# A change to a kernel

A Trainium2 kernel in raw Bass for eight cores. Each change is traced through the code before it is run; then its result is given, and at the end why.

## The inputs

From the reference program:

~~~python
D_MODEL = 1024
BATCH = 8
SEQ = 2048
DEPTH = 2
N_MIXERS = 2
N_CONV_LAYERS = (DEPTH + 1) // 2
N_ATTN_LAYERS = DEPTH // 2
CONV_WIDTH = 31
N_HEADS = 8
HEAD_DIM = D_MODEL // N_HEADS
MOBA_BLOCK = 256
MOBA_TOPK = 3
Q_CHUNK = 64
N_GROUPS = 4
EXPERTS_PER_GROUP = 4
N_EXPERTS = N_GROUPS * EXPERTS_PER_GROUP
EXPERT_HIDDEN = 512
EXPERT_TOPK = 2
PLE_DIM = 256
EPS = 1e-6
NEG_INF = -1e30
kernel_name = 'hybrid_conformer_moba_hmoe'
def setup_inputs(seed: int = 0) -> dict:
    key = jax.random.key(seed)
    ks = jax.random.split(key, 26)
    def nrm(k, shape, scale):
        return jax.random.normal(k, shape, jnp.float32) * scale
    def gain(k, shape):
        return 1.0 + 0.05 * jax.random.normal(k, shape, jnp.float32)
    D = D_MODEL
    return {
        'x': nrm(ks[0], (BATCH, SEQ, D), 1.0),
        'p': nrm(ks[1], (DEPTH, BATCH, SEQ, PLE_DIM), 1.0),
        'g_mix': gain(ks[2], (DEPTH, D)),
        'g_ffn': gain(ks[3], (DEPTH, D)),
        'g_ple': gain(ks[4], (DEPTH, D)),
        'conv_w_pw1': nrm(ks[5], (N_CONV_LAYERS, D, 2 * D), D ** -0.5),
        'conv_b_pw1': nrm(ks[6], (N_CONV_LAYERS, 2 * D), 0.02),
        'conv_w_dw': nrm(ks[7], (N_CONV_LAYERS, CONV_WIDTH, D), CONV_WIDTH ** -0.5),
        'conv_b_dw': nrm(ks[8], (N_CONV_LAYERS, D), 0.02),
        'conv_ln_g': gain(ks[9], (N_CONV_LAYERS, D)),
        'conv_ln_b': nrm(ks[10], (N_CONV_LAYERS, D), 0.02),
        'conv_w_pw2': nrm(ks[11], (N_CONV_LAYERS, D, D), D ** -0.5),
        'conv_b_pw2': nrm(ks[12], (N_CONV_LAYERS, D), 0.02),
        'attn_w_qkv': nrm(ks[13], (N_ATTN_LAYERS, D, 3 * D), D ** -0.5),
        'attn_q_gain': gain(ks[14], (N_ATTN_LAYERS, HEAD_DIM)),
        'attn_k_gain': gain(ks[15], (N_ATTN_LAYERS, HEAD_DIM)),
        'attn_w_o': nrm(ks[16], (N_ATTN_LAYERS, D, D), D ** -0.5),
        'moe_w_group': nrm(ks[17], (DEPTH, D, N_GROUPS), D ** -0.5),
        'moe_b_group': nrm(ks[18], (DEPTH, N_GROUPS), 0.01),
        'moe_w_router': nrm(ks[19], (DEPTH, N_GROUPS, D, EXPERTS_PER_GROUP), D ** -0.5),
        'moe_b_router': nrm(ks[20], (DEPTH, N_GROUPS, EXPERTS_PER_GROUP), 0.01),
        'moe_w_gate': nrm(ks[21], (DEPTH, N_EXPERTS, D, EXPERT_HIDDEN), D ** -0.5),
        'moe_w_up': nrm(ks[22], (DEPTH, N_EXPERTS, D, EXPERT_HIDDEN), D ** -0.5),
        'moe_w_down': nrm(ks[23], (DEPTH, N_EXPERTS, EXPERT_HIDDEN, D), EXPERT_HIDDEN ** -0.5),
        'ple_w_gate': nrm(ks[24], (DEPTH, D, D), D ** -0.5),
        'ple_w_proj': nrm(ks[25], (DEPTH, PLE_DIM, D), PLE_DIM ** -0.5),
    }
~~~

## The kernel

This version passes the check below. Parts that the changes do not touch are left out, as marked.

~~~python
from contextlib import ExitStack
import numpy as np
import concourse.bass as bass
import concourse.mybir as mybir
from concourse.bass_utils import run_bass_kernel_spmd
F32 = mybir.dt.float32
BF16 = mybir.dt.bfloat16
I32 = mybir.dt.int32
ESZ = {F32: 4, BF16: 2, I32: 4}
AF = mybir.ActivationFunctionType
ALU = mybir.AluOpType
AX = mybir.AxisListType
D = 1024
S_LEN = 2048
NC8 = 8
NTT = 4
TT = 512
HALO = 30
CAP = 384
XROWS = CAP + 128
NBR = 3
NSP = 2
NROW = 16 * XROWS + 128 * (NSP + 1)
NA = CAP // 128
IX1 = 16 * CAP
NIDX = IX1 + 16 * 128 + 128
PAGE = 4096
SB0 = 16512
SB1 = 229344
NOV = 10
NIN = 4096
NH = 8
HD = 128
NE = 16
EH = 512
PLE = 256
EPS = 1e-6
NCORES = 8
class Sched:
    def __init__(self, nc, ctx):
        self.nc = nc
        self.ctx = ctx
        self.eng = {'pe': nc.tensor, 'act': nc.scalar, 'dve': nc.vector, 'pool': nc.gpsimd, 'sp': nc.sync}
        self.sem = {}
        self.cnt = {}
        self.nsem = 0
        for e in ['pe', 'act', 'dve', 'pool']:
            self._new_sem(e)
        self.seen = {e: {} for e in self.eng}
        self.W = {}
        self.R = {}
        self.pend = {e: [] for e in self.eng}
        self.dma_sems = []
        self.dma_cnt = []
        self.dma_rr = {'hw': 0, 'sw': 0}
        self.dma_pool = {'hw': list(range(0, 8)), 'sw': list(range(8, 32))}
        for i in range(32):
            self.dma_sems.append(ctx.enter_context(nc.semaphore(f"dq{i}")))
# ... lines 59 to 63 left out
        self.nm = 0
    def alloc(self, name, shape, dt, c, top=False):
        n = ESZ[dt]
        for d in shape[1:]:
# ... lines 68 to 85 left out
    def release(self, a, b):
        hs = sorted(self.holes + [(a, b)])
        out = []
        for (x, y) in hs:
            if out and out[-1][1] == x:
                out[-1] = (out[-1][0], y)
            else:
                out.append((x, y))
        self.holes = out
    def _new_sem(self, e):
        self.nsem += 1
        self.sem[e] = self.ctx.enter_context(self.nc.semaphore(f"s_{e}_{self.nsem}"))
        self.cnt[e] = 0
    def regions(self, ap):
# ... lines 100 to 111 left out
        npart = dims[0][1]
        fd = sorted([(abs(s), n) for (s, n) in dims[1:] if n > 1 and s != 0], reverse=True)
        def expand(ds, base, budget):
            if not ds:
# ... lines 116 to 129 left out
        for (a, b) in expand(fd, f0, 32):
            a, b = a * es, b * es
            if base is None:
                out.append((name, p0, p0 + npart, a, b))
                continue
            a += base
            b += base
# ... lines 137 to 142 left out
    def _ov(a, r):
        return a[0] < r[2] and r[1] < a[1] and a[2] < r[4] and r[3] < a[3]
    def _collect(self, engine, ins, outs):
        toks = []
        rin = [r for a in ins for r in ([a] if isinstance(a, tuple) else self.regions(a))]
        rout = [r for a in outs for r in ([a] if isinstance(a, tuple) else self.regions(a))]
        same = engine == 'pe'
        for r in rin:
# ... lines 151 to 178 left out
    def _record(self, tok, rin, rout):
# ... lines 180 to 186 left out
        for r in rout:
# ... lines 188 to 193 left out
            if rl:
                rl[:] = [x for x in rl if not (x[0] >= r[1] and x[1] <= r[2] and x[2] >= r[3] and x[3] <= r[4])]
    def op(self, engine, fn, ins=(), outs=(), inc=True):
        toks, rin, rout = self._collect(engine, ins, outs)
        self._wait(engine, toks)
        ins_obj = fn(self.eng[engine])
        self.nops += 1
        if inc:
            if self.cnt[engine] >= 30000:
                self._new_sem(engine)
            self.cnt[engine] += 1
            ins_obj.then_inc(self.sem[engine], 1)
            tok = (self.sem[engine], self.cnt[engine], engine)
            for (pi, po) in self.pend[engine]:
                self._record(tok, pi, po)
            self.pend[engine] = []
            self._record(tok, rin, rout)
            return tok
        else:
            self.pend[engine].append((rin, rout))
            return None
    def dma(self, queue, out, in_, ins=(), outs=(), out_idx=None, in_idx=None, elem=0, **kw):
        kind = 'sw' if queue == 'pool' else 'hw'
        ind = out_idx is not None or in_idx is not None
        lst = self.dma_pool[kind]
        i = lst[self.dma_rr[kind] % len(lst)]
        self.dma_rr[kind] += 1
        sem = self.dma_sems[i]
        toks, rin, rout = self._collect('dma', [in_] + [a for a in (out_idx, in_idx) if a is not None] + list(ins),
                                        [out] + list(outs))
        if self.dma_cnt[i] > 0:
            toks.append((sem, self.dma_cnt[i], 'dma'))
        self._wait(queue, toks)
        if ind:
            ins_obj = self.eng[queue].indirect_dma_start(
                out, bass.IndirectOffsetOnAxis(out_idx, 0) if out_idx is not None else None,
                in_, bass.IndirectOffsetOnAxis(in_idx, 0) if in_idx is not None else None,
                element_offset=elem)
        else:
            ins_obj = self.eng[queue].dma_start(out=out, in_=in_, **kw)
        self.dma_cnt[i] += 16
        ins_obj.then_inc(sem, 16)
        tok = (sem, self.dma_cnt[i], 'dma')
        self._record(tok, rin, rout)
        return tok
    def wait_tok(self, engine, tok):
        self._wait(engine, [tok])
    def mm(self, out, lhsT, rhs, start, stop, inc=None, **kw):
        inc = True
        return self.op('pe', lambda e: e.matmul(out, lhsT=lhsT, rhs=rhs, start=start, stop=stop, **kw),
                       ins=[lhsT, rhs], outs=[out], inc=inc)
    def transpose(self, out, in_, ident):
        return self.op('pe', lambda e: e.transpose(out, in_, ident), ins=[in_, ident], outs=[out])
    def act(self, out, in_, func, bias=None, scale=None, eng='act'):
        ins = [in_]
        kw = {}
        if bias is not None:
            kw['bias'] = bias
            if not isinstance(bias, (int, float)):
                ins.append(bias)
        if scale is not None:
            kw['scale'] = scale
            if not isinstance(scale, (int, float)):
                ins.append(scale)
        return self.op('act', lambda e: e.activation(out=out, in_=in_, func=func, **kw), ins=ins, outs=[out])
    def tt(self, eng, out, in0, in1, op):
        return self.op(eng, lambda e: e.tensor_tensor(out=out, in0=in0, in1=in1, op=op), ins=[in0, in1], outs=[out])
    def ts(self, eng, out, in0, s1, op0, s2=None, op1=None):
        ins = [in0]
        if not isinstance(s1, (int, float)):
            ins.append(s1)
        if s2 is not None and not isinstance(s2, (int, float)):
            ins.append(s2)
        if op1 is None:
            return self.op(eng, lambda e: e.tensor_scalar(out=out, in0=in0, scalar1=s1, scalar2=None, op0=op0),
                           ins=ins, outs=[out])
        return self.op(eng, lambda e: e.tensor_scalar(out=out, in0=in0, scalar1=s1, scalar2=s2, op0=op0, op1=op1),
                       ins=ins, outs=[out])
    def stt(self, out, in0, scalar, in1, op0, op1):
        ins = [in0, in1]
        if not isinstance(scalar, (int, float)):
            ins.append(scalar)
        return self.op('dve', lambda e: e.scalar_tensor_tensor(out=out, in0=in0, scalar=scalar, in1=in1, op0=op0, op1=op1),
                       ins=ins, outs=[out])
    def copy(self, eng, out, in_):
        if eng == 'act':
            return self.op('act', lambda e: e.copy(out=out, in_=in_), ins=[in_], outs=[out])
        return self.op(eng, lambda e: e.tensor_copy(out=out, in_=in_), ins=[in_], outs=[out])
    def recip(self, out, in_):
        return self.op('dve', lambda e: e.reciprocal(out=out, in_=in_), ins=[in_], outs=[out])
    def reduce(self, out, in_, op):
        return self.op('dve', lambda e: e.tensor_reduce(out=out, in_=in_, axis=AX.X, op=op), ins=[in_], outs=[out])
    def memset(self, eng, ap, val):
        return self.op(eng, lambda e: e.memset(ap, val), ins=[], outs=[ap])
class Packer:
    def __init__(self):
        self.cols = []
        self.off = {}
        self.n = 0
    def add(self, name, arr):
        arr = np.ascontiguousarray(arr, dtype=np.float32)
        assert arr.shape[0] == 128, (name, arr.shape)
        arr = arr.reshape(128, -1)
        self.off[name] = self.n
        self.n += arr.shape[1]
        self.cols.append(arr)
    def build(self):
        return np.ascontiguousarray(np.concatenate(self.cols, axis=1))
def feat_cols(v):
    v = np.asarray(v, dtype=np.float32)
    return v.reshape(-1, 128).T
def prm_layout():
    off = {}
    n = 0
    for name, w in [('g_mix', 16), ('g_ffn', 16), ('g_ple', 16), ('b_pw1', 16), ('b_dwP', 32),
                    ('ln_gP', 32), ('ln_bP', 32), ('b_pw2', 8), ('q_gain', 1), ('k_gain', 1),
                    ('wr0', 160), ('wr1', 160), ('rb0', 20), ('rb1', 20)]:
        off[name] = n
        n += w
    return off, n
def pack_params(inp):
# ... lines 315 to 319 left out
    for nm, key in (('b_dwP', 'conv_b_dw'), ('ln_gP', 'conv_ln_g'), ('ln_bP', 'conv_ln_b')):
        pk.add(nm, np.tile(np.asarray(inp[key][0], dtype=np.float32).reshape(32, 32).T, (4, 1)))
# ... lines 322 to 329 left out
    for l in range(2):
        b = np.concatenate([np.asarray(inp['moe_b_group'][l], dtype=np.float32).reshape(4),
                            np.asarray(inp['moe_b_router'][l], dtype=np.float32).reshape(16)])
        pk.add(f'rb{l}', np.tile(b[None, :], (128, 1)))
# ... lines 334 to 337 left out
def pack_conv(inp):
    wdw = np.asarray(inp['conv_w_dw'][0], dtype=np.float32).reshape(31, 32, 32)
    wsh = np.zeros((4, 32, 32, 9, 4), dtype=np.float32)
    for i in range(4):
        for v in range(9):
            for j in range(4):
                k = 4 * v + i - j - 2
                if 0 <= k <= 30:
                    wsh[i, :, :, v, j] = wdw[k].T
    p = np.arange(128)
    blk = (p[:, None] // 32 == p[None, :] // 32).astype(np.float32)
    m32 = (p[:, None] % 32 == p[None, :] % 32).astype(np.float32)
    return np.ascontiguousarray(np.concatenate([wsh.reshape(128, 32 * 36), blk, m32], axis=1))
def cst_layout():
    off = {}
    n = 0
    for name, w in [('ident', 128), ('tri', 128), ('ab', 8 * 17), ('negm', 64), ('id9', 9), ('colv', 16),
                    ('ecol', 16), ('eid', 16), ('desc', 4), ('ovi', NOV), ('pid', 1)]:
        off[name] = n
        n += w
    return off, n
def make_consts():
    pk = Packer()
    pk.add('ident', np.eye(128, dtype=np.float32))
    p = np.arange(128)[:, None]
    f = np.arange(128)[None, :]
    pk.add('tri', (f >= p).astype(np.float32))
    slopes = np.array([2.0 ** (-(i + 1)) for i in range(8)], dtype=np.float64)
    ab = np.zeros((128, 8, 17), dtype=np.float64)
    for h in range(8):
        for d in range(17):
            ab[:, h, d] = slopes[h] * (np.arange(128) - 128.0 * (d - 1))
    pk.add('ab', ab.reshape(128, 136))
    negm = np.zeros((128, 8, 8), dtype=np.float32)
    for i8 in range(8):
        j = (8 + i8) // 2
        for n in range(8):
            if n >= j:
                negm[:, i8, n] = -1e30
    pk.add('negm', negm.reshape(128, 64))
    id9 = np.zeros((128, 9))
    id9[np.arange(8), np.arange(8)] = 1.0
    pk.add('id9', id9)
    colv = np.zeros((128, 8, 2))
    for h in range(8):
        colv[32 + h, h, :] = 1.0
        colv[64, h, 1] = 128.0 * slopes[h]
    pk.add('colv', colv.reshape(128, 16))
    one = np.ones((128, 1))
    pk.add('ecol', one * (np.arange(16)[None, :] * CAP - 1.0))
    pk.add('eid', one * np.arange(16)[None, :])
    pk.add('desc', one * np.array([[4.0, 3.0, 2.0, 1.0]]))
    pk.add('ovi', one * np.arange(NOV)[None, :])
    pk.add('pid', np.arange(128)[:, None])
    arr = pk.build()
    off, n = cst_layout()
    assert off == pk.off and n == arr.shape[1]
    return arr
def make_rh0():
    slopes = np.array([2.0 ** (-(i + 1)) for i in range(8)])
    rh0 = np.zeros((72, S_LEN), dtype=np.float32)
    rh0[32:40] = -slopes[:, None] * (np.arange(S_LEN) % 256)[None, :]
    rh0[64] = 1.0
    return rh0
def build_program(phases=('A', 'B0', 'C0', 'D', 'B1', 'C1'), debug=False):
    nc = bass.Bass("TRN2", target_bir_lowering=False)
    PO, NPRM = prm_layout()
    CO, NCST = cst_layout()
    def din(name, shape):
        return nc.dram_tensor(name, list(shape), F32, kind="ExternalInput").ap()
    xP = din("xP", [128, NTT, NC8, TT])
    pT = din("pT", [2, PLE, S_LEN])
    prm_d = din("prm", [128, NPRM])
    cst_d = din("cst", [128, NCST])
    cva_d = din("cva", [128, 32 * 36 + 256])
    rh0_d = din("rh0", [72, S_LEN])
    w_pw1 = din("w_pw1", [NC8, 128, 2 * D])
    w_pw2 = din("w_pw2", [128, NC8, D])
    w_qkv = din("w_qkv", [NH, 128, 3 * D])
    w_o = din("w_o", [128, NC8, D])
    w_moe = din("w_moe", [2, NE, 128, 3 * NIN])
    w16 = [nc.dram_tensor(f"w16_{l}", [NE, 128, 3 * NIN], BF16, kind="Internal").ap() for l in range(2)]
    xnd = nc.dram_tensor("xnd", [S_LEN, D], BF16, kind="Internal").ap()
    idxd = nc.dram_tensor("idxd", [NIDX, 1], I32, kind="Internal").ap()
    gpd = nc.dram_tensor("gpd", [NC8, 128, 4, TT], BF16, kind="Internal").ap()
    ysd = nc.dram_tensor("ysd", [NROW, D], F32, kind="Internal").ap()
    w_pg = din("w_pg", [2, 128, NC8, D])
    w_pp = din("w_pp", [2, PLE, D])
    yT = nc.dram_tensor("yT", [D, S_LEN], F32, kind="ExternalOutput").ap()
    dbg = nc.dram_tensor("dbg", [128, 8192], F32, kind="ExternalOutput").ap() if debug else None
    with ExitStack() as ctx:
        S = Sched(nc, ctx)
        def sb(name, shape, dt, c=ctx):
            return S.alloc(name, shape, dt, c)
        h = sb("h", [128, NC8, S_LEN], F32)
        xg = [None]
        slots = sb("slots", [128, 16, 2], I32)
        nov_all = sb("nov_all", [128, 2, 3], I32)
        def w_rows_of(l):
            return (w16[l] if l else w_moe[l]).rearrange("e p (a n) -> (e p a) n", n=2048)
        wcomb = sb("wcomb", [128, 2, 16], F32)
        prm = sb("prm_s", [128, NPRM], F32)
        cst = sb("cst_s", [128, NCST], F32)
        ones_bf = sb("ones_bf", [128, 128], BF16)
        tri_bf = sb("tri_bf", [128, 128], BF16)
# ... lines 443 to 446 left out
        PS = [ctx.enter_context(nc.psum_tensor(f"ps{i}", [128, 512], F32)) for i in range(8)]
        ps_rr = [0]
        ps_set = [list(range(8))]
        def next_ps():
            lst = ps_set[0]
            b = lst[ps_rr[0] % len(lst)]
            ps_rr[0] += 1
            return PS[b]
        ident = cst[:, CO['ident']:CO['ident'] + 128]
        def xn(c, lo, n):
            return xg[0][:, c, lo:lo + n]
        def P(name, j=0, n=1):
            return prm[:, PO[name] + j:PO[name] + j + n]
        S.dma('sp', cst[:], cst_d)
        S.dma('sp', prm[:], prm_d)
        x_toks = []
# ... lines 463 to 469 left out
        def pump(n):
            for _ in range(n):
                l, e, j = casts.pop(0)
                if len(cast_toks) >= 2:
                    S.wait_tok('pool', cast_toks[-2])
                cast_toks.append(S.dma('pool', w16[l][e, :, j * NIN:(j + 1) * NIN].rearrange("p (a n) -> p a n", n=2048),
                      w_moe[l, e, :, j * NIN:(j + 1) * NIN].rearrange("p (a n) -> p a n", n=2048),
                      outs=[("w16", 0, 1, (l * NE + e) * 3 + j, (l * NE + e) * 3 + j + 1)]))
        S.osem = ctx.enter_context(nc.semaphore("osem"))
        S.ocur = sb("ocur", [128, 8], I32)
        S.ocf = sb("ocf", [128, 8], F32)
        S.octr = sb("octr", [128, 1], F32)[:]
        S.owc = sb("owc", [128, 4], F32)
# ... lines 483 to 486 left out
        S.memset('dve', ones_bf[:], 1.0)
        S.copy('dve', tri_bf[:], cst[:, CO['tri']:CO['tri'] + 128])
        S.copy('dve', idb[:], ident)
        for i in range(16):
            S.ts('dve', tokid[:, i:i + 1], cst[:, CO['pid']:CO['pid'] + 1], float(i * 128), ALU.add)
        def tts(tt):
            return slice(tt * TT, (tt + 1) * TT)
        dbg_toks = []
        def dump(ap, col):
            if dbg is None:
                return
            np_, n = ap.shape[0], ap.shape[1]
            dbg_toks.append(S.dma('sp', dbg[0:np_, col:col + n], ap))
        def rms_tile(tt, gname, gl, out_fn):
            ps = next_ps()
            for c in range(NC8):
                S.act(sq[:, c % 2, :], h[:, c, tts(tt)], AF.Square)
                S.mm(ps[:], ones_bf[:], sq[:, c % 2, :], start=(c == 0), stop=(c == NC8 - 1))
            S.act(rt[:], ps[:], AF.Ln, bias=EPS, scale=1.0 / D)
            S.act(rstd[:], rt[:], AF.Exp, scale=-0.5)
            for c in range(NC8):
                S.stt(out_fn(c), h[:, c, tts(tt)], P(gname, gl * 8 + c), rstd[:], ALU.mult, ALU.mult)
        def barrier():
            toks = []
            for e in ['pe', 'act', 'dve', 'pool']:
                if S.cnt[e] > 0:
                    toks.append((S.sem[e], S.cnt[e], e))
            for i, sem in enumerate(S.dma_sems):
                if S.dma_cnt[i] > 0:
                    toks.append((sem, S.dma_cnt[i], 'dma'))
            for e in ['pe', 'act', 'dve', 'pool', 'sp']:
                S._wait(e, toks)
        def phase_A(pc):
            NG = 32
            GW = 8 + TT
            pb_ = ExitStack()
            if True:
                xg[0] = sb('xgA', [128, NC8, S_LEN], BF16, pc)
                gc = sb("gc", [128, NG, GW], BF16, pb_)
# ... lines 526 to 532 left out
                def load_w1(c):
                    S.dma('pool', w1[:, c % 4].rearrange("p q k n -> p (q k n)"), w_pw1[c])
# ... lines 535 to 547 left out
                def zero(n):
                    for _ in range(min(n, len(zj))):
                        j = zj.pop(0)
                        S.dma('sp', ysd[j * 128:(j + 1) * 128, :].rearrange("p (a n) -> p a n", n=512),
                              zt[:].unsqueeze(1).to_broadcast([128, 2, 512]), outs=[("ysdz", 0, 1, j, j + 1)])
                S.dma('sp', idxd.rearrange("(p a) o -> p (a o)", p=128), zi[:], outs=[("idx", 0, 1, 0, 100)])
                def build(c):
                    S.tt('dve', dg[:, c % 2], m32.unsqueeze(1).to_broadcast([128, 36, 4, 32]),
                         cva[:, c * 144:(c + 1) * 144].rearrange("p (a j) -> p a j", j=4).unsqueeze(3).to_broadcast([128, 36, 4, 32]),
                         ALU.mult)
# ... lines 558 to 560 left out
                def pw1(c, tt):
                    pa = next_ps()
                    pg = next_ps()
                    for k in range(NC8):
                        S.mm(pa[:], w1[:, c % 4, 0, k, :], xn(k, tt * TT, TT), k == 0, k == NC8 - 1)
                    for k in range(NC8):
                        S.mm(pg[:], w1[:, c % 4, 1, k, :], xn(k, tt * TT, TT), k == 0, k == NC8 - 1)
                    S.act(sg[:, tt % 2, :], pg[:], AF.Sigmoid, bias=P('b_pw1', 8 + c))
                    S.stt(gp[:, c % 3, :, tt * 128:(tt + 1) * 128].rearrange("p i u -> p u i"),
                          pa[:].rearrange("p (u i) -> p u i", i=4), P('b_pw1', c),
                          sg[:, tt % 2, :].rearrange("p (u i) -> p u i", i=4), ALU.add, ALU.mult)
                def regroup(c):
                    S.dma('sp', gpd[c], gp[:, c % 3], outs=[("gpd", 0, 1, c, c + 1)])
                    for i in range(4):
                        S.dma('sp', gc[32 * i:32 * i + 32, 4 * c:4 * c + 4, 8:GW],
                              gpd[c].rearrange("(g c) i u -> i c g u", c=32)[i], ins=[("gpd", 0, 1, c, c + 1)])
                    if c + 4 < NC8:
                        load_w1(c + 4)
                def stats(g):
                    S.mm(P1[:], blk[:], gc[:, g, 8:GW], g == 0, g == NG - 1)
                    S.mm(P2[:], blk[:], sq[:, g % 2, :], g == 0, g == NG - 1)
                def conv(c):
                    for gg in range(4):
                        g = 4 * c + gg
                        ps = next_ps()
                        for v in range(9):
                            S.mm(ps[:], dg[:, c % 2, gg * 9 + v].rearrange("p j c -> p (j c)"), gc[:, g, v:v + TT],
                                 v == 0, v == 8)
                        S.act(gc[:, g, 8:GW], ps[:], AF.Identity, bias=P('b_dwP', g))
                        S.act(sq[:, g % 2, :], gc[:, g, 8:GW], AF.Square)
                        if g:
                            stats(g - 1)
# ... lines 593 to 637 left out
                def pw2(tt):
                    for co in range(NC8):
                        ps = next_ps()
                        for k in range(NC8):
                            y = yx[:, k, :].rearrange("p (i u) -> p i u", i=4)[:, :, tt * 128:(tt + 1) * 128]
                            S.mm(ps[:].rearrange("p (i u) -> p i u", i=4), w2[:, k, co * 128:(co + 1) * 128], y,
                                 k == 0, k == NC8 - 1)
                        hv = h[:, co, tts(tt)].rearrange("p (u i) -> p i u", i=4)
                        S.stt(hv, ps[:].rearrange("p (i u) -> p i u", i=4), P('b_pw2', co), hv, ALU.add, ALU.add)
                return pw2
        def phase_B(l, tile_fn, prev):
            EC = CO['ecol']
            with ExitStack() as pc:
# ... lines 651 to 662 left out
                def load_w(e):
                    for j in range(3):
                        if l:
                            S.dma('sp', ring[e % NBR][:, j * NIN:(j + 1) * NIN], w16[l][e, :, j * NIN:(j + 1) * NIN],
                                  ins=[("w16", 0, 1, (l * NE + e) * 3 + j, (l * NE + e) * 3 + j + 1)])
                        else:
                            S.dma('pool', ring[e % NBR][:, j * NIN:(j + 1) * NIN].rearrange("p (a n) -> p a n", n=2048),
                                  w_moe[l, e, :, j * NIN:(j + 1) * NIN].rearrange("p (a n) -> p a n", n=2048))
                def load_ov(e):
                    for j in range(6):
                        S.dma('pool', ring[e % NBR][:, j * 2048:(j + 1) * 2048], w_rows_of(l),
                              in_idx=ov0[:, 2 + j, e - NE:e - NE + 1],
                              ins=[("w16", 0, 1, l * NE * 3, (l + 1) * NE * 3)])
# ... lines 676 to 687 left out
                def T(name, shape):
                    return sb(f"{name}_{l}", shape, F32, rc)
                NB = 12
                lb2 = T("r_lb", [128, 16, 20])
                R = {}
# ... lines 693 to 732 left out
                def bc(ap, n):
                    return ap.unsqueeze(2).to_broadcast([128, ap.shape[1], n])
                def first_of(t, tq, mq, nt):
                    S.tt('dve', tq[:], t, desc.unsqueeze(1).to_broadcast([128, nt, 4]), ALU.mult)
                    S.reduce(mq[:], tq[:], ALU.max)
                    S.tt('dve', t, tq[:], bc(mq[:], 4), ALU.is_equal)
                def xnorm(tt):
                    for c in range(NC8):
                        S.stt(xnb[:, tt % 2, c, :], h[:, c, tts(tt)], P('g_ffn', l * 8 + c), rstd[:], ALU.mult, ALU.mult)
                def rows(tt):
                    for i4 in range(4):
                        i = tt * 4 + i4
                        pb = next_ps()[:].bitcast(BF16)
                        for c in range(NC8):
                            S.transpose(pb[:, c * 128:(c + 1) * 128], xnb[:, tt % 2, c, i4 * 128:(i4 + 1) * 128], idb[:])
                        S.copy('act', xrow[:, i % 3, :], pb)
                        S.dma('sp', xnd[i * 128:(i + 1) * 128, :], xrow[:, i % 3, :], outs=[("xnd", 0, 1, i, i + 1)])
# ... lines 750 to 765 left out
                def back(t0, nt):
                    T1 = slice(t0, t0 + nt)
                    V = {k_: v_[:, 0:nt] for k_, v_ in R.items()}
# ... lines 769 to 844 left out
                def wts(t0, nt):
                    T1 = slice(t0, t0 + nt)
                    fl = "p t g e -> p t (g e)"
                    V = {k_: v_[:, 0:nt] for k_, v_ in R.items()}
# ... lines 849 to 863 left out
                def load_xs():
                    for q in range(NSP):
                        S.dma('pool', xs[:, q:q + 1], idxd, in_idx=ov0[:, 0, q:q + 1], ins=[("idx", 0, 1, 0, 51)])
# ... lines 867 to 960 left out
                NEX = NE + NSP
                tiles_of = [CAP // 128] * NE + [1] * NSP
                def load_x(e):
                    for a in range(tiles_of[e]):
                        S.dma('pool', xt[:, e % 2, a, :], xnd,
                              in_idx=xi[:, e * NA + a:e * NA + a + 1] if e < NE else xs[:, e - NE:e - NE + 1],
                              ins=[("xnd", 0, 1, 0, 16)])
                def trans(e, b):
                    for a in range(tiles_of[e]):
                        pb = next_ps()[:].bitcast(BF16)
                        for c in range(NC8):
                            S.transpose(pb[:, c * 128:(c + 1) * 128], xt[:, b, a, c * 128:(c + 1) * 128], idb2[:])
                        S.copy('act' if a == 1 else 'dve', xT_[:, b, :, a * 128:(a + 1) * 128],
                               pb.rearrange("p (c t) -> p c t", t=128))
                def wsl(e, j, k, lo, n):
                    w = EH if j < 2 else D
                    base = j * NIN + k * w + lo
                    return ring[e % NBR][:, base:base + n]
                def gate_up(e, b):
                    n = tiles_of[e] * 128
                    for hc in range(4):
                        pg = next_ps()
                        pu = next_ps()
                        for k in range(NC8):
                            S.mm(pg[:, 0:n], wsl(e, 0, k, hc * 128, 128), xT_[:, b, k, 0:n], k == 0, k == NC8 - 1)
                        for k in range(NC8):
                            S.mm(pu[:, 0:n], wsl(e, 1, k, hc * 128, 128), xT_[:, b, k, 0:n], k == 0, k == NC8 - 1)
                        S.act(sgs[:, hc % 2, 0:n], pg[:, 0:n], AF.Silu)
                        S.tt('dve', hdn[:, b, hc, 0:n], pu[:, 0:n], sgs[:, hc % 2, 0:n], ALU.mult)
# ... lines 990 to 1032 left out
        def overflow(l, nov_i, tok_nov, ovf, ring, xt, xT_, hdn, ysb, idb2, wfull, xs, c_loads, some):
            T_, A_, V, G, Y = nc.tensor, nc.scalar, nc.vector, nc.gpsimd, nc.sync
            engs_ = (T_, A_, V, G, Y)
            engs = [e.engine for e in engs_]
            why = "a count of 16 experts"
            def val(j, hi):
                return nc.values_load(nov_i[0:1, j:j + 1], engines=engs, min_val=0, max_val=hi,
                                      skip_runtime_bounds_check_because=why)
# ... lines 1041 to 1049 left out
            def to(e):
                if cur[0] is not None and cur[0] is not e:
                    sync()
                cur[0] = e
                return e
            def sync():
                if cur[0] is not None and cur[0] is not G and cur[0] is not Y:
                    cur[0].drain()
                nc.all_engine_barrier()
                cur[0] = None
            def gdma(fns):
                to(G)
                for f in fns:
                    f().then_inc(osem, 16)
                G.drain()
            def w_fns():
                return [lambda j=j: G.indirect_dma_start(ring[0][:, j * 2048:(j + 1) * 2048], None, w_rows,
                                                         bass.IndirectOffsetOnAxis(ci[:, 2 + j:3 + j], 0))
                        for j in range(6)]
            def w0(j, k, lo, n):
                base = j * NIN + k * (EH if j < 2 else D) + lo
                return ring[0][:, base:base + n]
# ... lines 1072 to 1200 left out
        def phase_C(l, held, early_out=None, nxt=None):
            wpg, wpp, ptb, cc = held
            with ExitStack() as pc:
# ... lines 1204 to 1209 left out
                RC, RD = PS[7], PS[6]
                ps_set[0] = list(range(6))
                def gather(i):
                    if i < 16:
                        for k in range(2):
                            S.dma('pool', gb[:, i % 3, k, :], ysd, in_idx=slots[:, i, k:k + 1],
                                  ins=[("ysd", 0, 1, 0, 64), ("ysdz", 0, 1, 0, 100)])
                sq4 = sb(f"sq4_{l}", [128, 4, TT], BF16, pc)
                def prep(i):
                    if i < 16:
                        g = gb[:, i % 3]
                        S.act(g[:, 0, :], g[:, 0, :], AF.Copy, scale=wcomb[:, 0, i:i + 1])
                        S.stt(g[:, 0, :], g[:, 1, :], wcomb[:, 1, i:i + 1], g[:, 0, :], ALU.mult, ALU.add)
                def combine(i):
                    if i >= 16:
                        return
                    g = gb[:, i % 3]
                    for q in range(2):
                        ps = next_ps()
                        for c4 in range(4):
                            c = q * 4 + c4
                            S.transpose(ps[:, c4 * 128:(c4 + 1) * 128], g[:, 0, c * 128:(c + 1) * 128], ident)
                        hv = h[:, q * 4:q * 4 + 4, i * 128:(i + 1) * 128]
                        S.tt('dve', hv, ps[:].rearrange("p (a b) -> p a b", b=128), hv, ALU.add)
                    gather(i + 3)
                def sqs(tt, half):
                    for c in range(half * 4, half * 4 + 4):
                        S.act(sq4[:, c % 4, :], h[:, c, tts(tt)], AF.Square)
                def ssum(ps, half):
                    for c in range(half * 4, half * 4 + 4):
                        S.mm(ps[:], ones_bf[:], sq4[:, c % 4, :], start=(c == 0), stop=(c == NC8 - 1))
                    if half:
                        S.act(rt[:], ps[:], AF.Ln, bias=EPS, scale=1.0 / D)
                        S.act(rstd[:], rt[:], AF.Exp, scale=-0.5)
                def norm(tt, dst, gname, gl, half):
                    for c in range(half * 4, half * 4 + 4):
                        S.stt(dst[:, c, tts(tt)], h[:, c, tts(tt)], P(gname, gl * 8 + c), rstd[:], ALU.mult, ALU.mult)
# ... lines 1247 to 1262 left out
                for tt in range(NTT):
# ... lines 1264 to 1269 left out
                    for co in range(NC8):
# ... lines 1271 to 1280 left out
                        for k in range(NC8):
                            S.mm(pg[:], wpg[:, k, co * 128:(co + 1) * 128], xgC[:, k, tts(tt)], k == 0, k == NC8 - 1)
                        for k in range(2):
                            S.mm(pp[:], wpp[:, k, co * 128:(co + 1) * 128], ptb[:, k, tts(tt)], k == 0, k == 1)
                        S.act(sgc[:, r % 2, :], pg[:], AF.Sigmoid)
                        S.tt('dve', tc_[:, r % 3, :], pp[:], sgc[:, r % 2, :], ALU.mult)
# ... lines 1287 to 1306 left out
        class Attn:
            def __init__(self):
                self.xc = ExitStack()
                self.pc = ExitStack()
                self.xg = sb('xgD', [128, NC8, S_LEN], BF16, self.xc)
            def load_head(self, hh):
                b = hh % 2
                for j in range(3):
                    S.dma('pool', self.wh[:, b, j].rearrange("p k n -> p (k n)"), w_qkv[hh, :, j * D:(j + 1) * D])
            def pre(self):
                self.wh = S.alloc("wh", [128, 2, 3, NC8, HD], BF16, self.pc, True)
                self.load_head(0)
                self.load_head(1)
        def phase_D(pd, dd_):
            SCALE = HD ** -0.5
            VW = HD + 1
            pc, xc = dd_.pc, dd_.xc
            wh, load_head = dd_.wh, dd_.load_head
            if True:
                xg[0] = dd_.xg
                ao = sb("ao", [128, NH, S_LEN], BF16, pd)
                qT_ = sb("qT", [128, 2, S_LEN], BF16, pc)
                kT_ = sb("kT", [128, 2, S_LEN], BF16, pc)
                vh = sb("vh", [128, 2, 16, VW], BF16, pc)
                q32 = sb("q32", [128, 2, TT], F32, pc)
# ... lines 1332 to 1334 left out
                msk = sb("msk", [128, 8, 8], F32, pc)
                rh = sb("rh", [128, 2, S_LEN], BF16, pc)
                esl = sb("esl", [128, 2, 2, 9, 128], BF16, pc)
                qgs = sb("qgs", [128, 1], F32, pc)
# ... lines 1339 to 1342 left out
                NPT = 4
# ... lines 1344 to 1350 left out
                MISC = PS[7]
                a_rr, s_rr, p_rr, o_rr = [0], [0], [0], [0]
                def bank(rr, lst):
                    rr[0] += 1
                    return PS[lst[(rr[0] - 1) % len(lst)]]
                def proj(hh, first=False):
                    b = hh % 2
                    for par in range(2):
                        S.op('dve', lambda e, par=par: e.tensor_scalar(
                            out=esl[0:72, b, par], in0=cst[0:72, CO['id9']:CO['id9'] + 9].unsqueeze(2).to_broadcast([72, 9, 128]),
                            scalar1=cst[0:72, CO['colv'] + hh * 2 + par:CO['colv'] + hh * 2 + par + 1], scalar2=None,
                            op0=ALU.add),
                            ins=[cst[0:72, CO['id9']:CO['id9'] + 9], cst[0:72, CO['colv']:CO['colv'] + 16]],
                            outs=[esl[0:72, b, par]])
                    tiles = [(1, tt) for tt in range(NTT)] + [(0, tt) for tt in range(NTT)]
                    pst = {}
                    def A(n):
                        j, tt = tiles[n]
                        if first and n == 2:
                            rms_tile(3, 'g_mix', 1, lambda c: xn(c, 3 * TT, TT))
                        ps = bank(a_rr, [5, 6])
                        for k in range(NC8):
                            S.mm(ps[:], wh[:, b, j, k, :], xn(k, tt * TT, TT), k == 0, k == NC8 - 1)
                        S.act(sq[:, n % 2, :], ps[:], AF.Square)
                        pst[n] = ps
                    def B(n):
                        S.mm(MISC[:], ones_bf[:], sq[:, n % 2, :], True, True)
                        S.act(rtD[n % 2][:], MISC[:], AF.Ln, bias=EPS, scale=1.0 / HD)
                        S.act(rsD[n % 2][:], rtD[n % 2][:], AF.Exp, scale=-0.5)
                    def C(n):
                        j, tt = tiles[n]
                        d32 = q32[:, n % 2, :]
                        if j == 1:
                            S.stt(d32, pst[n][:], P('k_gain'), rsD[n % 2][:], ALU.mult, ALU.mult)
                            S.copy('dve', kT_[:, b, tts(tt)], d32)
                            S.reduce(ksum[:, b, 2 * tt:2 * tt + 2], d32.rearrange("p (a b) -> p a b", b=256), ALU.add)
                        elif tt < 2:
                            S.stt(qT_[:, b, tts(tt)], pst[n][:], qgs[:], rsD[n % 2][:], ALU.mult, ALU.mult)
                        else:
                            S.stt(d32, pst[n][:], P('q_gain'), rsD[n % 2][:], ALU.mult, ALU.mult)
                            S.ts('dve', qT_[:, b, tts(tt)], d32, SCALE, ALU.mult)
                    for n in range(10):
                        if n >= 2:
                            C(n - 2)
                        if first and 1 <= n <= 8:
                            B(n - 1)
                        if n < 8:
                            A(n)
                        if not first and 1 <= n <= 8:
                            B(n - 1)
                        yield
                    for tt in (2, 3):
                        for i4 in range(4):
                            i8 = tt * 4 + i4 - 8
                            S.mm(MISC[:, i8 * 8:(i8 + 1) * 8], q32[:, tt % 2, i4 * 128:(i4 + 1) * 128], ksum[:, b], True, True)
                    S.tt('dve', gs[:], MISC[:, 0:64].rearrange("p (a b) -> p a b", b=8),
                         cst[:, CO['negm']:CO['negm'] + 64].rearrange("p (a b) -> p a b", b=8), ALU.add)
                    for i8 in range(8):
                        S.op('dve', lambda e, i8=i8: e.max(out=top8[:, i8, :], in_=gs[:, i8, :]),
                             ins=[gs[:, i8, :]], outs=[top8[:, i8, :]])
                    S.tt('dve', msk[:], gs[:], top8[:, :, 2:3].to_broadcast([128, 8, 8]), ALU.is_lt)
                    S.ts('dve', msk[:], msk[:], -30000.0, ALU.mult)
                    yield
                    for g4 in range(4):
                        ps = bank(a_rr, [5, 6])
                        for i4 in range(4):
                            i = g4 * 4 + i4
                            for k in range(NC8):
                                S.mm(ps[:, i4 * 128:(i4 + 1) * 128], xn(k, i * 128, 128), wh[:, b, 2, k, :],
                                     k == 0, k == NC8 - 1)
                            if i4 == 1:
                                yield
                        S.copy('act', vh[:, b, g4 * 4:(g4 + 1) * 4, 0:HD], ps[:].rearrange("p (a b) -> p a b", b=HD))
                        if g4 < 2:
                            for i4 in range(4):
                                S.transpose(MISC[0:8, i4 * 128:(i4 + 1) * 128], msk[:, g4 * 4 + i4, :], ident)
                            S.copy('dve', rh[0:8, b, 1024 + g4 * 512:1024 + (g4 + 1) * 512], MISC[0:8, :])
                        yield
                    if hh + 2 < NH:
                        load_head(hh + 2)
                def attention(hh, side, nside):
                    b = hh % 2
                    steps, taken = [0], [0]
                    late = []
                    def tick():
                        steps[0] += 1
                        while side is not None and taken[0] * 34 < steps[0] * nside:
                            taken[0] += 1
                            next(side, None)
                    def emit_s(jq, n):
                        own = n == jq
                        c0 = 128 if own else 0
                        ssel = 8 if (own or jq <= 3) else n
                        ps = bank(s_rr, [2, 3, 4])
                        q0 = jq * 256
                        for par in range(2):
                            lo = q0 + (c0 if par else 0)
                            w = q0 + 256 - lo
                            o = ps[:, par * 256:par * 256 + w]
                            kt = 2 * n + par
                            S.mm(o, kT_[:, b, kt * 128:(kt + 1) * 128], qT_[:, b, lo:lo + w], True, False)
                            S.mm(o, esl[0:72, b, par, ssel, :], rh[0:72, b, lo:lo + w], False, True)
                        pb = pt_[:, p_rr[0] % NPT]
                        p_rr[0] += 1
                        tot = 384 if own else 512
                        dlt = 2 * jq - 2 * n + 1
                        S.act(pb.rearrange("p a b -> p (a b)")[:, 0:tot], ps[:, 0:tot], AF.Exp,
                              bias=cst[:, CO['ab'] + hh * 17 + dlt:CO['ab'] + hh * 17 + dlt + 1])
                        if own:
                            S.tt('dve', pb[:, :, 0:128], pb[:, :, 0:128],
                                 tri_bf[:].unsqueeze(1).to_broadcast([128, 2, 128]), ALU.mult)
                        return pb
                    def emit_pv(jq, n, pb, pod):
                        own = n == jq
                        for par in range(2):
                            for qi in range(2):
                                if own and par and not qi:
                                    continue
                                col = 0 if (own and par) else qi * 128
                                S.mm(pod[:, qi * VW:(qi + 1) * VW], pb[:, par, col:col + 128], vh[:, b, 2 * n + par, :],
                                     n == 0 and par == 0 and qi == 0, own and (par == 1 or qi == 0), skip_group_check=True)
                    def finish(jq, pod):
                        r = rec[:, jq % 2, :]
                        pv = pod[:, 0:2 * VW].rearrange("p (a b) -> p a b", b=VW)
                        S.recip(r.unsqueeze(2), pv[:, :, HD:VW])
                        S.tt('dve', aot[:, jq % 2], pv[:, :, 0:HD], r.unsqueeze(2).to_broadcast([128, 2, HD]), ALU.mult)
                        def tail():
                            ps = bank(s_rr, [2, 3, 4])[:].bitcast(BF16)
                            for qi in range(2):
                                S.transpose(ps[:, qi * 128:(qi + 1) * 128], aot[:, jq % 2, qi, :], idb[:])
                            S.copy('dve', ao[:, hh, jq * 256:(jq + 1) * 256], ps[:, 0:256])
                        late.append(tail)
                    work = [(jq, n) for jq in range(8) for n in range(jq + 1)]
                    LA = 2
                    pbs = {}
# ... lines 1486 to 1489 left out
                        if i + LA < len(work):
                            pbs[i + LA] = emit_s(*work[i + LA])
                        tick()
                        if n == 0:
                            pods[jq] = bank(o_rr, [0, 1])
                        emit_pv(jq, n, pbs.pop(i), pods[jq])
                        if n != jq and late:
                            late.pop(0)()
                        if n == jq:
                            finish(jq, pods[jq])
                            if jq >= 2:
                                pump(1)
                    while late:
                        late.pop(0)()
                    while side is not None and next(side, 0) is None:
                        pass
                ps_set[0] = [0, 1, 2, 3, 4]
                for _ in proj(0, True):
                    pass
                ps_set[0] = list(range(8))
                for hh in range(NH):
                    side = proj(hh + 1) if hh + 1 < NH else None
                    if side is None:
                        xc.close()
                        wo = sb("wo", [128, NC8, D], BF16, pd)
                        for c in range(0, NC8, 2):
                            S.dma('pool', wo[:, c:c + 2, :], w_o[:, c:c + 2, :])
                    attention(hh, side, 19)
                while casts:
                    pump(1)
                pc.close()
                def pwo(tt):
                    for co in range(NC8):
                        ps = next_ps()
                        for k in range(NC8):
                            S.mm(ps[:], wo[:, k, co * 128:(co + 1) * 128], ao[:, k, tts(tt)], k == 0, k == NC8 - 1)
                        S.tt('dve', h[:, co, tts(tt)], ps[:], h[:, co, tts(tt)], ALU.add)
                return pwo
        yv = yT.rearrange("(c p) t -> p c t", p=128)
        out_toks = []
        stored = [False]
        prev, tile_fn = None, None
        for ph in phases:
            if ph == 'A':
                prev = ExitStack()
                tile_fn = phase_A(prev)
            elif ph == 'B0':
                held = phase_B(0, tile_fn, prev)
            elif ph == 'B1':
                held = phase_B(1, tile_fn, prev)
            elif ph == 'C0':
                attn = Attn()
                phase_C(0, held, nxt=attn)
            elif ph == 'C1':
                if ph == phases[-1] and dbg is None:
                    phase_C(1, held, early_out=lambda co, tt: out_toks.append(
                        S.dma('sp', yv[:, co, tt * TT:(tt + 1) * TT], h[:, co, tt * TT:(tt + 1) * TT])))
                    stored[0] = True
                else:
                    phase_C(1, held)
# ... lines 1550 to 1560 left out
_CACHE = {}
LAST = {}
def pk_rows(w):
    w = np.asarray(w, dtype=np.float32)
    return np.ascontiguousarray(w.reshape(-1, 128, w.shape[1]).transpose(1, 0, 2))
def pack_moe(inputs):
    g = np.asarray(inputs['moe_w_gate'], dtype=np.float32).reshape(2, NE, 8, 128, EH).transpose(0, 1, 3, 2, 4)
    u = np.asarray(inputs['moe_w_up'], dtype=np.float32).reshape(2, NE, 8, 128, EH).transpose(0, 1, 3, 2, 4)
    d = np.asarray(inputs['moe_w_down'], dtype=np.float32).reshape(2, NE, 4, 128, D).transpose(0, 1, 3, 2, 4)
    return np.ascontiguousarray(np.concatenate([a.reshape(2, NE, 128, NIN) for a in (g, u, d)], axis=3))
def run(inputs, phases=('A', 'B0', 'C0', 'D', 'B1', 'C1'), debug=False):
    key = (tuple(phases), debug)
    if key not in _CACHE:
# ... lines 1574 to 1577 left out
    prm = pack_params(inputs)
    cst = make_consts()
    shared = {
        "prm": prm, "cst": cst, "cva": pack_conv(inputs), "rh0": make_rh0(),
        "w_pw1": pk_rows(inputs['conv_w_pw1'][0]).reshape(128, NC8, 2, NC8, 128).transpose(3, 0, 2, 1, 4).reshape(NC8, 128, 2 * D).copy(),
        "w_pw2": pk_rows(inputs['conv_w_pw2'][0]),
# ... lines 1584 to 1600 left out
def kernel(**inputs):
    return run(inputs)
~~~

## The check

Each version is built for the chip and then run in the instruction-level simulator with its race detector on. The run must end, and the outputs must be finite and agree with the reference within bounds. A version can fail by a data race, a semaphore race, a deadlock, NaN or inf, wrong values, a read of memory that it has not written, or a refusal by the build. The simulator fills memory that was never written with NaN and refuses most reads of bytes that still belong to an earlier tile. The race detector takes semaphore waits and drains, with what follows from them, as order. Queue order serves between TensorE's matmuls and transposes, except in the row-tile case below; on another engine it does not order a compute instruction's write after an earlier compute instruction's read, whatever the distance. It also counts as data races, when nothing orders them, two engines on one PSUM bank and 32-partition quadrant, reads included; two matmuls from different row tiles of one tiling mode into one bank and quadrant; and two Pool instructions in which different Q7 cores both read or both write the same 16 partitions, the cores being counted from each operand's start partition. A wait on an engine's compute instruction covers its earlier compute instructions. Most reads of SBUF or PSUM bytes last written under another tensor's name are refused, padding included.

## Change 1, to the kernel above

~~~diff
--- before.py
+++ after.py
@@ -24,6 +24,7 @@
 NA = CAP // 128
 IX1 = 16 * CAP
 NIDX = IX1 + 16 * 128 + 128
+NSTEEP = 2
 PAGE = 4096
 SB0 = 16512
 SB1 = 229344
@@ -396,7 +397,7 @@
 def make_rh0():
     slopes = np.array([2.0 ** (-(i + 1)) for i in range(8)])
     rh0 = np.zeros((72, S_LEN), dtype=np.float32)
-    rh0[32:40] = -slopes[:, None] * (np.arange(S_LEN) % 256)[None, :]
+    rh0[32:32 + NSTEEP] = -slopes[:NSTEEP, None] * (np.arange(S_LEN) % 256)[None, :]
     rh0[64] = 1.0
     return rh0
 def build_program(phases=('A', 'B0', 'C0', 'D', 'B1', 'C1'), debug=False):
@@ -1392,6 +1393,8 @@
                     for n in range(10):
                         if n >= 2:
                             C(n - 2)
+                        if 2 <= n < 8:
+                            yield
                         if first and 1 <= n <= 8:
                             B(n - 1)
                         if n < 8:
@@ -1443,19 +1446,26 @@
                         ssel = 8 if (own or jq <= 3) else n
                         ps = bank(s_rr, [2, 3, 4])
                         q0 = jq * 256
+                        flat = hh >= NSTEEP
+                        plain = flat and ssel == 8
                         for par in range(2):
                             lo = q0 + (c0 if par else 0)
                             w = q0 + 256 - lo
                             o = ps[:, par * 256:par * 256 + w]
                             kt = 2 * n + par
-                            S.mm(o, kT_[:, b, kt * 128:(kt + 1) * 128], qT_[:, b, lo:lo + w], True, False)
+                            S.mm(o, kT_[:, b, kt * 128:(kt + 1) * 128], qT_[:, b, lo:lo + w], True, plain)
+                            if plain:
+                                continue
                             S.mm(o, esl[0:72, b, par, ssel, :], rh[0:72, b, lo:lo + w], False, True)
                         pb = pt_[:, p_rr[0] % NPT]
                         p_rr[0] += 1
                         tot = 384 if own else 512
                         dlt = 2 * jq - 2 * n + 1
-                        S.act(pb.rearrange("p a b -> p (a b)")[:, 0:tot], ps[:, 0:tot], AF.Exp,
-                              bias=cst[:, CO['ab'] + hh * 17 + dlt:CO['ab'] + hh * 17 + dlt + 1])
+                        pf_ = pb.rearrange("p a b -> p (a b)")
+                        for lo, hi in ((0, 256), (256, tot)) if plain else ((0, tot),):
+                            ai = CO['ab'] + hh * 17 + dlt + flat - (lo > 0)
+                            S.op('act', lambda e, lo=lo, hi=hi, ai=ai: e.activation(out=pf_[:, lo:hi], in_=ps[:, lo:hi], func=AF.Exp, bias=cst[:, ai:ai + 1]),
+                                 ins=[ps[:, 0:tot], cst[:, ai:ai + 1]], outs=[pf_[:, lo:hi]])
                         if own:
                             S.tt('dve', pb[:, :, 0:128], pb[:, :, 0:128],
                                  tri_bf[:].unsqueeze(1).to_broadcast([128, 2, 128]), ALU.mult)
@@ -1514,7 +1524,7 @@
                         wo = sb("wo", [128, NC8, D], BF16, pd)
                         for c in range(0, NC8, 2):
                             S.dma('pool', wo[:, c:c + 2, :], w_o[:, c:c + 2, :])
-                    attention(hh, side, 19)
+                    attention(hh, side, 25)
                 while casts:
                     pump(1)
                 pc.close()
~~~

### Trace

1. The hunks, in order.
 - `NSTEEP = 2`: a new module constant.
 - `make_rh0`: rows 32 and 33 keep `-slope*(q%256)`. Rows 34 to 39 become zero. Row 64 stays 1.
 - `proj`: an extra `yield` after `C(n - 2)` for n = 2..7, in a generator that uses PS[5], PS[6], PS[7], `sq`, `q32`, `rtD`, `rsD`.
 - `emit_s`: for heads 2..7 with `ssel == 8` the second matmul goes and `stop` is `plain`. It touches PS[2..4], `esl`, `rh`.
 - `emit_s`: the Exp becomes one or two activations with index `ai` into `cst` 'ab', writing `pf_`, a view of `pt_`.
 - `attention(hh, side, 25)` replaces 19.

2. `make_rh0` shapes. `slopes[:NSTEEP, None]` is (2,1) times (1,2048), assigned to `rh0[32:34]`, shape (2,2048). The array still has 72 rows, so the `rh0_d` shape [72, S_LEN] is kept. Rows 34..39 are written zeros from the host, not missing bytes.

3. What did the second matmul contribute? `esl[0:72, b, par, ssel]` is the `id9` column `ssel` plus `colv` of (hh, par). Column 8 of `id9` is all zero, because only `id9[0..7, 0..7]` is set. `colv` has 1 at row 32+h and, for par 1 only, `128*slope` at row 64. With ssel = 8 the product is `rh[32+h] + par*128*slope`.
 For hh ≥ 2 the first term is now zero, leaving only `par*128*slope`. With ssel = n there is also the mask row n, which stays, since `plain` requires `ssel == 8`.

4. Is dropping `-slope*(q%256)` legal for heads 2..7? It is constant over keys for one query, so the softmax ratio cancels it, if every key block of that head drops it. Plain steps drop it with the matmul, and non-plain steps read zero in row 32+hh. Heads 0 and 1 keep it everywhere, as `flat` is false. `finish` divides by the ones column summed from the same `pb`, so the constant cancels.

5. The bias index. `ab[:, h, d] = slope*(p - 128*(d-1))`, and the old `dlt = 2*jq - 2*n + 1` gave `slope*(p - 256*(jq-n))`.
 - Flat and plain, columns 0..255 (par 0): `ai` uses dlt+1, giving `slope*(p - 256Δ - 128)`.
 - Flat and plain, columns from 256 (par 1): `lo > 0` gives dlt, so `slope*(p - 256Δ)`. It exceeds par 0 by 128*slope, as required.
 - Flat, not plain: one piece with dlt+1, and row 64 of the matmul adds 128*slope for par 1. Result: `slope*(p - 256Δ - 128 + 128*par)`.
 All three carry the same offset of -128*slope. For example, jq=5, hh=3: n=5 is plain and n=0..4 are not; both kinds share the offset, so their sums in `pod` mix correctly.
 - Steep: `flat` False and `plain` False give dlt, the old index.
 Bounds: the greatest dlt is 15 at jq=7, n=0, so the flat index is 16, inside 17 columns. For hh=7 it is 119+16 = 135 of 136. The smallest is dlt=1 at n=jq.

6. Could the missing term overflow or underflow? The worst flat head is 2, slope 0.125. The greatest bias is 0.125*(127) ≈ 15.9. Queries and keys are normalised to 128 entries, so the scaled score is about 11.3 times gains near 1, perhaps 14. exp(30) ≈ 1e13 is finite in F32 and BF16, and keys above the diagonal are finite before `tri_bf` multiplies them by 0.
 At the low end, the query with q%256 = 0 has its own key at bias -16, with score no lower than about -14: exp(-30) ≈ 1e-13, still normal. `recip` of that sum is about 1e13 and is multiplied by equally small values. Head 0, where 0.5*127 plus a score would be near the F32 limit, is not flat. No NaN source appears.

7. PSUM groups. Plain: `S.mm(..., True, plain)` is start and stop in one matmul, a complete group. The par 1 start clears the bank's bits, as the Trainium skill's PSUM page says `first_mm` does, but par 0's group is already finished and its data is not cleared. Non-plain: par 0's two matmuls finish before par 1 starts.

8. Written extents. Own block: par 0 writes columns 0..255 and par 1 writes `w = 128`, columns 256..383; `tot = 384`, so the pieces are (0,256) and (256,384). Otherwise w=256 twice and tot=512. In `pb` the second piece is `pb[:,1,0:...]`, which `emit_pv` reads at col 0 for own par 1. No unwritten column is read.

9. Does the split open a bank race? Each activation declares `ins=[ps[:, 0:tot], ...]`, broader than its read. So the first waits for the par 1 matmul too, and PE is not writing that bank while ACT reads. Three bank turns later, the next par 0 matmul writes columns 0..255, which overlap both recorded reads, so it also waits for the second activation. A `tail` transpose starting at column 0 overlaps both likewise. Had the second declared only columns from 256, that first write would not have covered it by these printed lines. `_collect` and `_record` are partly left out; the printed overlap test `_ov` is what the argument uses.

10. Output side: `outs=[pf_[:,lo:hi]]` are disjoint and together cover 0..tot. The DVE `tri_bf` multiply takes `pb[:, :, 0:128]`, touching both pieces, and `emit_pv` reads its own par, each carrying its writer. The second piece's write after older PV reads of that `pt_` slot is declared by itself. NPT=4 with LA=2 is unchanged.
 The lambda binds `lo`, `hi`, `ai` by default and runs at once. The operand kinds are as before: PSUM F32 in, BF16 SBUF out, and a [128,1] bias. `ai` is an int plus bools, still an int. Reusing `lo` harms nothing after the par loop.

11. Yields. Old count: 10 (loop) + 1 + 4*2 = 19. The new condition adds n=2..7, six, giving 25, which matches `attention(hh, side, 25)`. In `tick`, step 33 reaches taken=25 and step 35 makes 26, which resumes past the last yield into `load_head`. Step 36 calls `next(side, None)` on an exhausted generator, harmless. The closing `while` drains in any case, so `proj(7)` is complete before `xc.close()`.

12. What can now run between `C(n-2)` and `B`/`A(n)`? Attention uses banks 0,1 and 2,3,4; proj uses 5,6 and MISC 7, with separate round-robin counters. `sq`, `q32`, `rtD` and `pst` are not touched by attention, and `qT_`, `kT_`, `esl` are indexed by the other parity `b`. `A(n)` still follows `C(n-2)`, which reads the bank it overwrites. In the first call, `for _ in proj(0, True)` simply steps through, and `rms_tile` at n=2 keeps its place.

13. Counts: 14 extra activations per flat head, 84 in all, and 168 fewer matmuls. `op` rolls the semaphore at 30000 itself, so no fixed wait value depends on this.

14. Weighing: the riskiest new access is the second Exp reading columns from 256 of a score bank while PE later refills it. It is closed by `ins=[ps[:, 0:tot], cst[:, ai:ai + 1]]`. The riskiest arithmetic is the index offset, equal across all three forms. No fault was found, so the forecast is a pass, with small residual risk in numeric tolerance and in the lines left out.

Verdict before the run: it passes the check (chance of passing: 93 in 100).

### Result

The version passed the check. It also gave the right result on a Trainium2 chip.

## Why change 1 passed

A near version failed with a data race:

~~~text
PsumBankConflict: PSUM bank conflict (core 0): Activation READ(ps3) and the earlier PE WRITE(ps3) both use PSUM bank 3, partitions 0-31, and nothing orders them: the earlier instruction is PE instruction #5110 and engine Activation is only synchronized with PE instructions through #5109.
Prior Instruction I-14297 :  PE Matmult out=[dt.float32@ps3_set+256:[[512, 128], [1, 128]]] in=[dt.bfloat16@qT_12085_set+128:[[4096, 128], [1, 128]], dt.bfloat16@kT_12086_set+128:[[4096, 128], [1, 128]]] start_tensor_calc=True stop_tensor_calc=True tile_size=(128, 128) tile_position=(0, 0)  update:S[s_pe_1]++1
[cut]
~~~

From that version to this one:

~~~diff
--- before.py
+++ after.py
@@ -1465,5 +1465,6 @@
                         for lo, hi in ((0, 256), (256, tot)) if plain else ((0, tot),):
                             ai = CO['ab'] + hh * 17 + dlt + flat - (lo > 0)
-                            S.act(pf_[:, lo:hi], ps[:, lo:hi], AF.Exp, bias=cst[:, ai:ai + 1])
+                            S.op('act', lambda e, lo=lo, hi=hi, ai=ai: e.activation(out=pf_[:, lo:hi], in_=ps[:, lo:hi], func=AF.Exp, bias=cst[:, ai:ai + 1]),
+                                 ins=[ps[:, 0:tot], cst[:, ai:ai + 1]], outs=[pf_[:, lo:hi]])
                         if own:
                             S.tt('dve', pb[:, :, 0:128], pb[:, :, 0:128],
~~~

For flat heads a plain step writes one score bank with two matmuls: par 0 fills columns 0..255, par 1 starts at 256. The Exp is now two activations, and the first reads only columns 0..255. Dependencies come from the declared regions, compared by `_ov` byte by byte, while the checker counts any two engines on one bank and quadrant as a conflict.

`ins=[ps[:, 0:tot], cst[:, ai:ai + 1]]` closes that gap. The first activation also depends on the par 1 matmul, and the later par 0 write, columns 0..255, also waits for the second activation's read.

The near version used `S.act(pf_[:, lo:hi], ps[:, lo:hi], ...)`, declaring just the piece. Its message shows a PE write at `ps3_set+256`, 128 wide, which is the own-block par 1 matmul. Activation was synchronized only through #5109, and the write is #5110. The reading activation is likely the first piece; #5109 is likely the par 0 matmul. Before the change a single Exp over `ps[:, 0:tot]` covered both halves.

The rule is in the check and the message. The Trainium skill's PSUM page states the same: guard PSUM by bank and quadrant, since on trn2 disjoint columns of one bank still collide.

The trace in hindsight. The forecast was right. Step 9 decided it: it found that each activation declares more than it reads, that the first therefore waits for the par 1 matmul, and that the next par 0 write waits for the second. The near run confirms the first half; the near version narrowed the second activation's read as well, but its printed message reports only the par 1 write, so the later write is not shown by a run. Recounted: 14 plain steps per flat head give 84 extra activations and 168 fewer matmuls, and the last bias index is 135 of 136. Step 9 leans on `_collect` and `_record`, partly left out. Step 6's score bound of about 14 is an estimate; the pass settles that no NaN arises for these inputs.

To carry over. When one PSUM read is split into column pieces while tracking goes by byte region, check that each piece still waits for every matmul writing that bank and quadrant, and that the bank's next write waits for every piece.
